# A change to a kernel

A Trainium2 kernel in raw Bass. Each change is traced through the code before it is run; then its result is given, and at the end why.

## The inputs

From the reference program:

~~~python
D_MODEL = 1024
BATCH = 1
SEQ = 512
DEPTH = 1
GRID_W = 64
D_MIX = D_MODEL
EPS = 1e-6
CONV_W = 256
CONV_K = 3
NA_HEADS = 4
NA_DH = 64
NA_W = NA_HEADS * NA_DH
NA_KH = 8
NA_KW = 16
GDN_HEADS = 4
GDN_DK = 128
GDN_DV = 128
GDN_W = GDN_HEADS * GDN_DV
GDN_CONV_K = 3
GDN_CHUNK = 64
GDN_QKV = 2 * GDN_HEADS * GDN_DK + GDN_W
IN_SPLITS = (CONV_W, CONV_W, CONV_W, NA_W, NA_W, NA_W, GDN_QKV, GDN_W, 2 * GDN_HEADS, 2 * GDN_HEADS)
D_IN = 3 * CONV_W + 3 * NA_W + GDN_QKV + GDN_W + 4 * GDN_HEADS
N_GROUPS = 4
EXPERTS_PER_GROUP = 8
N_EXPERTS = N_GROUPS * EXPERTS_PER_GROUP
TOP_K = 2
D_EXPERT = 512
MOE_BLOCK = 256
CHUNK = 64
GM_BLOCK = 128
GM_GROUP_DIM = 128
GM_WIDTH = D_MODEL
GM_GROUPS = GM_WIDTH // GM_GROUP_DIM
HG_DK = 128
HG_DV = 128
HG_HEADS = D_MODEL // 128
HG_KWIDTH = HG_HEADS * HG_DK
HG_WIDTH = HG_HEADS * HG_DV
HG_CHUNK = 16
D_FF = -((-8 * D_MODEL) // (3 * 256)) * 256
PLE_DIM = 256
ALPHA = (2.0 * DEPTH) ** 0.25
BETA = (8.0 * DEPTH) ** -0.25
def setup_inputs(seed=0):
    out = dict(first_inputs(seed))
    for name, value in second_inputs(seed + 1).items():
        if name != "x":
            out[name + "_2"] = value
    for name, value in third_inputs(seed + 2).items():
        if name != "x":
            out[name + "_3"] = value
    return out
def setup_inputs(seed=0):
    import zlib
    import numpy as np
    out = dict(_drawn_inputs(seed))
    spreads = {}
    factors = {'gdn_norm_w': 2.909,
     'router_group_b': 4.058,
     'router_expert_b': 3.47,
     'post_norm1_3': 8.0,
     'conv_b_3': 2.783,
     'conv_ln_g_3': 2.692,
     'conv_b_out_3': 2.743,
     'lambda_q1_3': 8.0,
     'lambda_k1_3': 6.316,
     'head_norm_3': 3.004,
     'pre_norm2_3': 2.756}
    for name, (base, spread) in spreads.items():
        noise = np.random.default_rng([zlib.crc32(name.encode()), seed]).standard_normal(out[name].shape)
        drawn = base * np.exp(spread * noise) if base else spread * noise
        out[name] = __import__('jax').numpy.asarray(drawn.astype(out[name].dtype))
    for name, factor in factors.items():
        out[name] = (out[name] * factor).astype(out[name].dtype)
    return out
~~~

## The kernel

This version passes the check below. Parts that the changes do not touch are left out, as marked.

~~~python
from contextlib import ExitStack
import concourse.bass as bass
from concourse import mybir
ALU = mybir.AluOpType
ACT = mybir.ActivationFunctionType
AX_X = mybir.AxisListType.X
F32 = mybir.dt.float32
R = mybir.dt.float32r
I32 = mybir.dt.int32
U32 = mybir.dt.uint32
P = 128
T = 512
TT = T // P
D = 1024
KD = D // P
# ... lines 16 to 18 left out
NA_H, NA_DH, GRID, NA_ROWS = 4, 64, 64, 8
RPB_H, RPB_W = 15, 31
GH, GD, GC = 4, 128, 64
GN = T // GC
N_EXP, D_EXP, EPG, N_GRP = 32, 512, 8, 4
CAP = 64
N_UNEVEN = 4
N_SPILL = (2 * T - N_EXP) // CAP
N_BLK = N_EXP + N_SPILL + 1
N_PAIR = N_BLK // 2
# ... lines 29 to 61 left out
CHAINS = {
# ... lines 63 to 78 left out
    "vector_a": (("small_set", 1), ("ada_summed_up", 1), ("ada_ready", 1), ("gdn_conved", 12), ("gate_t", 1), ("gate_g", 1), ("gate_done", 2), ("bias_ready", 8), ("y_conv", 2), ("na_scored", 8), ("ada_rest", 1), ("l2_done", 8),
                 ("g_diff", 8), ("scan_state", 14), ("gdn_sum", 4),
                 ("route_sub", 1), ("route_diff", 1), ("route_oh", 1), ("route_place", 1),
                 ("route_done", 1), ("x_moe", 8), ("lb_diff", 2), ("spatial", 4),
# ... lines 83 to 97 left out
def plan(w):
# ... lines 99 to 108 left out
    def cols(c0, n, step=512):
# ... lines 110 to 165 left out
    slot, places, held, loads = 0, RING, [None] * RING, [0] * RING
# ... lines 167 to 169 left out
    for i, g in enumerate(order):
# ... lines 171 to 177 left out
        loads[slot] += 1
        g.index, g.slot, g.load, g.held = i, slot, loads[slot], held[slot]
# ... lines 180 to 186 left out
RING = 4
def build(nc, w, out):
    L, order = plan(w)
    ctx = ExitStack()
    with ctx:
        sems = {}
        def sem(name):
            if name not in sems:
                sems[name] = ctx.enter_context(nc.semaphore(name))
            return sems[name]
        def signal(name):
            return sem(CHAIN_OF[name][0])
        def seen(name, value):
            chain, base = CHAIN_OF[name]
            return sem(chain), base + value
# ... lines 202 to 216 left out
        def parts(ap):
            for at, n, twin in twins[ap.tensor.name]:
                if at <= ap.offset < at + n:
                    return bass.AP(tensor=twin, offset=ap.offset - at, ap=[[n, P]] + [list(d) for d in ap.ap[1:]])
# ... lines 221 to 223 left out
        x = overlaid("x", [P, KD, T], [KD])
        h = overlaid("h", [P, KD, T], [KD])
        A = overlaid("A", [P, 48, T], [48 - PARTS_FROM], PARTS_FROM)
# ... lines 227 to 234 left out
        tok_rows = dram("tok_rows", [T, D])
# ... lines 236 to 241 left out
        def spread(ap, n, at=1):
            dims = [list(d) for d in ap.ap]
            return bass.AP(tensor=ap.tensor, offset=ap.offset, ap=dims[:at] + [[0, n]] + dims[at:])
# ... lines 245 to 255 left out
            def step(ins):
                eng.wait_ge(sem(name), then(ins, name))
            return step
        def weights_here(pe, g):
            pe.wait_ge(sem(f"ring_loaded{g.slot}"), 16 * g.load)
# ... lines 261 to 265 left out
        def project(pe, gs, rhs, first=None):
            for g in gs:
                weights_here(pe, g)
                for m in range(g.tiles):
                    tile = g.first_tile + m
                    bank_free(pe, tile)
                    for k in range(g.kt):
                        if first and g is gs[0] and m == 0:
                            first(k)
# ... lines 275 to 284 left out
        def project_deep(pe, gs, rhs):
            at, k_at = 0, 0
            for g in gs:
                last = g.tiles > 0
                weights_here(pe, g)
                first_tile = g.first_tile
                for m in range(4):
                    if k_at == 0:
                        bank_free(pe, first_tile + m)
                    for k in range(g.kt):
                        mm = pe.matmul(bank[(first_tile + m) % 4][:], ring_tile(g)[:, k, m * P:(m + 1) * P],
                                       rhs(k_at + k), start=(k_at + k == 0), stop=(last and k == g.kt - 1))
                    if last:
                        mm.then_inc(sem("tile_ready"), 1)
                if not last:
                    mm.then_inc(sem("partial_ready"), 1)
                k_at = 0 if last else k_at + g.kt
        class Slice:
            def __init__(self, g, m=None, k0=None):
                self.g, self.m, self.k0 = g, m, k0
                self.first = not m and not k0
# ... lines 306 to 337 left out
        def split_high(act, s, high, rhs=None, rhs_high=None):
            if s.before:
                act.wait_ge(sem(s.before.free[0]), s.before.free[1])
            if s.first:
                act.wait_ge(sem(f"ring_loaded{s.g.slot}"), 16 * s.g.load)
# ... lines 343 to 355 left out
        def project_begin(pe, slices, high, r_high, r_low, ready, first):
# ... lines 357 to 366 left out
            for i, s in enumerate(slices):
                tile, w_high = s.g.first_tile + s.m, s.shaped(high(s.q % 2))
                for k in range(s.g.kt):
                    if i == 0:
                        first(k)
# ... lines 372 to 374 left out
        def project_split(pe, slices, high, r_high, r_low, first=None, between=None, behind=None):
            for i, s in enumerate(slices):
# ... lines 377 to 380 left out
                for k in range(g.kt):
                    if i == 0 and first:
                        first(k)
# ... lines 384 to 390 left out
        def project_tokens_split(pe, slices, high, l_high, l_low, first):
            for i, s in enumerate(slices):
# ... lines 393 to 395 left out
                for t in range(TT):
# ... lines 397 to 399 left out
                    for k in range(2):
                        if g is slices[0].g and t == 0:
                            first(s.k0 + k)
# ... lines 403 to 409 left out
        def project_deep_split(pe, slices, high, r_high, r_low, start=True):
            for s in slices:
# ... lines 412 to 414 left out
                for m in range(4):
# ... lines 416 to 418 left out
                    for k in range(2):
                        t = slice(k * T, (k + 1) * T)
# ... lines 421 to 432 left out
        def read_tile(eng, tile, first=False):
            eng.wait_ge(sem("tile_ready"), tile + 1)
            if first and tile:
# ... lines 436 to 505 left out
        def norm_dve(dve, n, src, rstd, gain, dst, xc=None, ready=(), between=None,
                     centre=None, last=None, also=None):
# ... lines 508 to 520 left out
            if last:
                last()
# ... lines 523 to 531 left out
        W = lambda i: A[:, i, :]
# ... lines 533 to 544 left out
        def bias_loads(sp):
            for half in range(2):
                dst = bias[64 * half:64 * half + 64, :, 64 * half:64 * half + RPB_H * GRID]
                sp.dma_start(dst, w["na_bias"]).then_inc(sem("bias_in"), 16)
# ... lines 549 to 574 left out
        def ada_sum(dve, g, cond, step, ks=range(KD)):
            t = ring_tile(g)
            for k in ks:
                if k == 0:
                    dve.wait_ge(sem(f"ring_loaded{g.slot}"), 16 * g.load)
# ... lines 580 to 599 left out
        def ada_act(act, g, first=False):
            b = read_tile(act, g.first_tile, first)
# ... lines 602 to 619 left out
        late_high = lambda s: lambda slot: ring[:, 3, 2 * T * slot:2 * T * (slot + 1)]
# ... lines 621 to 698 left out
        def in_act(act):
# ... lines 700 to 707 left out
            for j, tile in enumerate(gdn_tiles):
                split(j + 4)
                if j == 9:
                    act.wait_ge(sem(f"ring_loaded{ab_in.slot}"), 16 * ab_in.load)
# ... lines 712 to 748 left out
        def conv3(dve, step, dst, src, taps):
            step(dve.tensor_scalar(dst, src, taps(1), None, ALU.mult))
            step(dve.scalar_tensor_tensor(dst[:, 1:T], src[:, 0:T - 1], taps(0), dst[:, 1:T], ALU.mult, ALU.add))
            return dve.scalar_tensor_tensor(dst[:, 0:T - 1], src[:, 1:T], taps(2), dst[:, 0:T - 1], ALU.mult, ALU.add)
# ... lines 753 to 804 left out
        probs2_t = lambda v, s: ring[:, 3, (2 * (v % 2) + s) * T:(2 * (v % 2) + s + 1) * T]
# ... lines 806 to 846 left out
        def na_dve(dve):
# ... lines 848 to 855 left out
            for v, (i, q) in enumerate(na_pairs):
# ... lines 857 to 860 left out
                for s in range(2):
                    ins = dve.scalar_tensor_tensor(na_biased(v)[:, s, :], score_bank(v, s)[:], NA_DH ** -0.5,
                                                   bias[:, 2 * i + s, at:at + T], ALU.mult, ALU.add)
# ... lines 864 to 907 left out
        def scratch(d, i):
# ... lines 909 to 912 left out
            return ring[:, 2 + d, i * T:(i + 1) * T]
# ... lines 914 to 955 left out
        def gdn_softplus_act(act):
            sp = tmp[:, 32:64]
            act.wait_ge(sem("rows_in"), 16)
            act.wait_ge(*seen("gate_t", 1))
            step = ordered(act, "gate_act")
            step(act.activation(sp, tmp[:, 0:32], ACT.Abs))
            step(act.activation(sp, sp, ACT.Exp, scale=-1.0))
            act.activation(sp, sp, ACT.Ln, bias=one).then_inc(signal("gate_softplus"), 1)
# ... lines 964 to 1267 left out
        out_high = lambda slot: ring[:, 3, (3 + 2 * slot) * T:(5 + 2 * slot) * T]
        MIXED = (0, 1, 2, 3, 12, 13, 14, 15)
        mixed_high = lambda k: ring[:, 2, (3 + k) * T:(4 + k) * T] if k < 4 else Hn(k)
# ... lines 1271 to 1302 left out
                step(dve.scalar_tensor_tensor(W(12 + j), W(12 + j), col("gdn_norm_w"), W(20 + j), ALU.mult, ALU.mult))
                dve.tensor_tensor(W(12 + j), W(12 + j), W(24 + j), ALU.mult).then_inc(signal("y_gdn"), 1)
                if j:
                    mixed_low(3 + j)
            mixed_low(7)
        def gdn_out_act(act):
            for j in range(GH):
                act.wait_ge(*seen("gdn_sum", j + 1))
                act.activation(W(16 + j), W(12 + j), ACT.Square).then_inc(signal("gdn_squared"), 1)
            act.preload_act_table(ACT.Ln)
            for j in range(GH):
                act.wait_ge(*seen("gdn_summed", j + 1))
                act.activation(W(20 + j), bank[4 + j][:], ACT.Ln, bias=eps, scale=1.0 / GD)\
                    .then_inc(sem("gdn_logged"), 1)
            act.wait_ge(sem("gdn_logged"), GH)
            for j in range(GH):
                act.activation(W(20 + j), W(20 + j), ACT.Exp, scale=-0.5).then_inc(signal("gdn_std"), 1)
            for j in range(GH):
                act.wait_ge(*seen("y_gdn", j + 1))
                high_of(act, mixed_high(4 + j), W(12 + j)).then_inc(sem("mixed_high"), 1)
        def gdn_out_pe(pe):
            pe.wait_ge(*seen("scan_out", 2 * GN))
            for j in range(GH):
                pe.wait_ge(*seen("gdn_squared", j + 1))
                pe.matmul(bank[4 + j][:], sq("ones"), W(16 + j), start=True, stop=True).then_inc(signal("gdn_summed"), 1)
        def out_pe(pe):
            project_split(pe, out_slices, out_high, mixed_high, lambda k: W(MIXED[k]),
                          first=lambda k: pe.wait_ge(sem("mixed_split"), k + 1),
                          behind=lambda k: norm_sum(pe, "n2", k, TMP))
            norm_sum(pe, "n2", KD - 1, TMP)
        def out_act(act):
            for j in range(KD):
                if j + 2 < len(out_slices):
                    split_high(act, out_slices[j + 2], out_high)
                act.wait_ge(sem("tile_read"), L["out"][0].first_tile + j + 1)
                norm_square(act, "n2", j, X(j), TMP)
        def add_gated(dve, gs, gate, n):
            for j, tile in enumerate(tiles_of(*gs)):
                if j + 2 < len(out_slices):
                    split_low(dve, out_slices[j + 2], out_high)
                b = read_tile(dve, tile, j == 0)
                dve.scalar_tensor_tensor(X(j), b[:], gate(j), X(j), ALU.mult, ALU.add)\
                    .then_inc(sem("tile_read"), 1)
        route_w = A[:, 32, 0:288].rearrange("p (k n) -> p k n", k=KD)
        grp8 = A[:, 33, 0:32]
        gmax8 = A[:, 33, 32:64]
        gidx8 = A[:, 33, 64:96].bitcast(U32)
        emax8 = A[:, 33, 96:128]
        eidx8 = A[:, 33, 128:160].bitcast(U32)
        gsel = A[:, 33, 160:176]
        gneg = A[:, 33, 176:192]
        gexp = A[:, 33, 192:208]
        gtop = A[:, 33, 208:212]
        gid = A[:, 33, 212:216]
        eid = A[:, 33, 216:224]
        r1 = A[:, 33, 224:228]
        r2 = A[:, 33, 228:232]
        gates = A[:, 33, 232:240]
        rank = A[:, 33, 240:248]
        over = A[:, 33, 248:256]
        slot_of = A[:, 33, 256:264]
        pos = A[:, 33, 264:272]
        up_to = A[:, 33, 272:280]
        tok_id = A[:, 33, 296:300]
        n_spill = A[:, 33, 304:336]
        spill_end = A[:, 33, 336:368]
        spill_start = A[:, 33, 368:400]
        by_rank = lambda i: A[:, 37, 32 * i:32 * i + 32]
        r_bonus, r_key, r_order, r_light, r_fold, r_extra, r_off, r_over, r_place = (by_rank(i) for i in range(9))
        of_expert = A[:, 37, 288:384]
        step64 = A[:, 37, 384:392]
        step128 = A[:, 37, 392:417]
        up128 = A[:, 38, 0:P]
        of_token = A[:, 38, P:P + 24]
        wide = A[:, 22:24, :].rearrange("p a n -> p (a n)")
# ... lines 1378 to 1383 stand in the diff
        ohs_before = A[:, 32, 288:448]
        table_f = A[:, 34, 400:448]
        table_i = A[0:1, 34, 448:496].bitcast(I32)
        oh = A[:, 35, 0:256]
        prod = A[:, 35, 256:512]
        slot_tok = A[:, 36, 0:N_PAIR].bitcast(U32)
        slot_cur = A[:, 36, 64:66].bitcast(U32)
        slot_pairs = A[:, 36, 128:128 + 2 * N_PAIR]
        slot_now = A[:, 36, 192:194]
        on_pos = lambda i: A[:, 42 + i // 4, (i % 4) * P:(i % 4 + 1) * P]
        on_both = lambda i: A[:, 40:42, i * 32:i * 32 + N_PAIR]
        logit_rows = A[0:36, 39, :]
        def tokens_pe(pe):
            pe.wait_ge(sem("route_in"), 32)
            for k in range(KD):
                pe.wait_ge(*norm_at("n2", "out", k + 1))
                mm = pe.matmul(bank[5][0:36, :], route_w[:, k, :], Hn(k), start=(k == 0), stop=(k == KD - 1))
            mm.then_inc(sem("logit_rows"), 1)
            for i in range(2 * TT):
                if i == 1:
                    pe.wait_ge(sem("logit_rows_here"), 1)
                    for t in range(TT):
                        mm = pe.transpose(bank[4][:, 36 * t:36 * t + 36], logit_rows[:, t * P:(t + 1) * P],
                                          sq("ident")[0:36, 0:36])
                    mm.then_inc(sem("logits_here"), 1)
                if i >= 2:
                    pe.wait_ge(sem("tok_rows_ready"), i - 1)
                for k in range(4):
                    kk = 4 * (i % 2) + k
                    mm = pe.transpose(bank[6 + i % 2][:, k * P:(k + 1) * P], Hn(kk)[:, (i // 2) * P:(i // 2 + 1) * P],
                                      sq("ident"))
                mm.then_inc(signal("tok_turned"), 1)
            pe.wait_ge(*seen("route_oh", 1))
            pe.matmul(bank[4][:, 0:160], sq("ones"), ohs_before, start=True, stop=False)
            mm = pe.matmul(bank[4][:, 0:128], sq("before"), ohs, start=False, stop=True)
            mm.then_inc(signal("route_cum"), 1)
            pe.wait_ge(*seen("route_place", 1))
            for i in range(2 * TT):
                mm = pe.matmul(bank[5][:, 0:2 * N_PAIR], on_pos(i), on_both(i), start=(i == 0), stop=(i == 2 * TT - 1))
            mm.then_inc(signal("slot_tokens"), 1)
        def tokens_act(act):
            act.wait_ge(*seen("y_gdn", GH))
            rw = A[:, 32, 0:288].rearrange("p (k n) -> p k n", k=KD)
            act.dma_start(rw[:, :, 0:4], w["router_group_w"].rearrange("(k p) n -> p k n", p=P))\
                .then_inc(sem("route_in"), 16)
            act.dma_start(rw[:, :, 4:36], w["router_expert_w"].rearrange("(k p) n -> p k n", p=P))\
                .then_inc(sem("route_in"), 16)
        def tokens_act2(act):
            act.wait_ge(sem("logit_rows"), 1)
            act.activation(logit_rows, bank[5][0:36, :], ACT.Copy).then_inc(sem("logit_rows_here"), 1)
            for i in range(2 * TT):
                if i == 5:
                    act.wait_ge(*seen("route_sub", 1))
                    act.activation(gexp, gexp, ACT.Exp).then_inc(signal("route_exp"), 1)
                act.wait_ge(*seen("tok_turned", i + 1))
                act.activation(W(i), bank[6 + i % 2][:], ACT.Copy).then_inc(sem("tok_rows_ready"), 1)
            act.wait_ge(sem("tok_rows_ready"), 2 * TT)
            act.dma_start(tok_rows.rearrange("(t p) n -> p t n", p=P),
                          A[:, 0:8, :].rearrange("p (t a) n -> p t (a n)", t=TT)).then_inc(sem("tok_out"), 16)
            act.wait_ge(*seen("route_diff", 1))
            act.activation(r1, r1, ACT.Exp).then_inc(signal("route_exp"), 1)
        def route_dve(dve):
            step = ordered(dve, "route_dve")
            iota = square_iota
            dve.tensor_scalar(step64, iota[:, 0:8], float(CAP), None, ALU.mult)
            dve.tensor_scalar(step128, iota[:, 0:N_PAIR + 1], float(P), None, ALU.mult)
            dve.tensor_scalar(up128, iota, float(P), None, ALU.subtract)
            step(dve.tensor_scalar(r_bonus, iota[:, 0:32], -1.0, None, ALU.mult))
            for i, far in enumerate((1.0, -1.0)):
                dve.memset(r_bonus[:, i:i + 1], far * 2.0 ** 20)
            for t in range(TT):
                step(dve.tensor_scalar(tok_id[:, t:t + 1], part_id[:, 0:1], float(P * t), None, ALU.add))
            dve.wait_ge(sem("logits_here"), 1)
            raw = bank[4][:, 0:144].rearrange("p (t n) -> p t n", t=TT)
            rg, re = row("router_group_b", 4), row("router_expert_b", 32)
# ... lines 1459 to 1479 left out
                s8 = slice(8 * t, 8 * t + 8)
                step(dve.max(emax8[:, s8], el[:, 32 * t:32 * t + 32]))
                step(dve.max_index(eidx8[:, s8], emax8[:, s8], el[:, 32 * t:32 * t + 32]))
            step(dve.tensor_copy(eid.rearrange("p (t n) -> p t n", t=TT), t4(eidx8)[:, :, 0:2]))
            dve.tensor_tensor(r1, t4(emax8)[:, :, 1], t4(emax8)[:, :, 0], ALU.subtract).then_inc(signal("route_diff"), 1)
            e32 = lambda ap: ap.rearrange("p (s n) -> p s n", n=32)
            step(dve.tensor_tensor(e32(oh), spread(iota[:, 0:32], 8), spread(eid, 32, at=2), ALU.is_equal))
            ohk = oh.rearrange("p (t k n) -> p t k n", t=TT, k=2)
            step(dve.tensor_tensor(t4(ohs), ohk[:, :, 0, :], ohk[:, :, 1, :], ALU.add))
            ob = lambda t: ohs_before[:, 32 * t:32 * t + 32]
            oc = lambda t: ohs[:, 32 * t:32 * t + 32]
            dve.memset(ob(0), 0.0)
            step(dve.tensor_copy(ob(1), oc(0)))
            for t in range(2, TT):
                step(dve.tensor_tensor(ob(t), ob(t - 1), oc(t - 1), ALU.add))
            dve.tensor_tensor(ob(TT), ob(TT - 1), oc(TT - 1), ALU.add).then_inc(signal("route_oh"), 1)
            dve.wait_ge(*seen("route_exp", 2))
            step(dve.tensor_scalar(r2, r1, 1.0, None, ALU.add))
            step(dve.reciprocal(r2, r2))
            step(dve.tensor_tensor(gates[:, 0:4], r2, gtop, ALU.mult))
            step(dve.tensor_tensor(gates[:, 4:8], gates[:, 0:4], r1, ALU.mult))
            dve.wait_ge(*seen("route_cum", 1))
            pk = prod.rearrange("p (t k n) -> p t k n", t=TT, k=2)
            for k in range(2):
                step(dve.tensor_tensor(pk[:, :, k, :], ohk[:, :, k, :], t4(bank[4][:, 0:128]), ALU.mult))
            step(dve.tensor_reduce(rank, e32(prod), AX_X, ALU.add))
            cnt = bank[4][:, 128:160]
            step(dve.scalar_tensor_tensor(r_key, cnt, 32.0, r_bonus, ALU.mult, ALU.add))
            step(dve.tensor_tensor(e32(wide), spread(r_key, 32), spread(r_key, 32, at=2), ALU.is_gt))
            step(dve.tensor_reduce(r_order, e32(wide), AX_X, ALU.add))
            step(dve.tensor_scalar(r_light, r_order, 15.5, None, ALU.is_gt))
            step(dve.tensor_scalar(r_fold, r_order, -1.0, 15.5, ALU.mult, ALU.add))
            step(dve.scalar_tensor_tensor(r_fold, r_order, 15.5, r_fold, ALU.subtract, ALU.max))
            step(dve.tensor_scalar(r_extra, r_fold, 15.0 - N_UNEVEN, CAP / 2.0, ALU.is_gt, ALU.mult))
            step(dve.scalar_tensor_tensor(r_extra, r_fold, 15.0, r_extra, ALU.is_lt, ALU.mult))
            step(dve.scalar_tensor_tensor(r_off, r_extra, float(CAP), r_light, ALU.add, ALU.mult))
            step(dve.scalar_tensor_tensor(r_over, r_light, 2.0 * CAP, r_extra, ALU.mult, ALU.add))
            base, away, above = (of_expert[:, 32 * i:32 * i + 32] for i in range(3))
            step(dve.scalar_tensor_tensor(above, r_off, -2.0, r_over, ALU.mult, ALU.add))
            step(dve.scalar_tensor_tensor(base, r_fold, -float(P), r_off, ALU.mult, ALU.add))
            step(dve.scalar_tensor_tensor(r_over, cnt, float(CAP), above, ALU.subtract, ALU.subtract))
            step(dve.tensor_tensor(prod.rearrange("p (e n) -> p e n", n=8), spread(r_over, 8, at=2), spread(step64, 32),
                                   ALU.is_gt))
            step(dve.tensor_reduce(n_spill, prod.rearrange("p (e n) -> p e n", n=8), AX_X, ALU.add))
            step(dve.tensor_tensor_scan(spill_end, sq("ones")[:, 0:32], n_spill, 0.0, ALU.mult, ALU.add))
            step(dve.tensor_tensor(spill_start, spill_end, n_spill, ALU.subtract))
            step(dve.scalar_tensor_tensor(away, spill_start, float(CAP), above, ALU.mult, ALU.subtract))
            step(dve.tensor_tensor(away, away, base, ALU.subtract))
            each = wide[:, 0:768].rearrange("p (s a n) -> p s a n", s=8, a=3)
            step(dve.tensor_tensor(each, spread(e32(oh), 3, at=2),
                                   spread(of_expert.rearrange("p (a n) -> p a n", a=3), 8), ALU.mult))
            got = of_token.rearrange("p (s a) -> p s a", s=8)
            step(dve.tensor_reduce(got, each, AX_X, ALU.add))
            step(dve.scalar_tensor_tensor(over, rank, float(CAP), got[:, :, 2], ALU.subtract, ALU.is_ge))
            step(dve.tensor_tensor(over, over, got[:, :, 1], ALU.mult))
            step(dve.scalar_tensor_tensor(slot_of, rank, 15.5 * P, got[:, :, 0], ALU.add, ALU.add))
            step(dve.tensor_tensor(slot_of, slot_of, over, ALU.add))
            reach = reached.rearrange("p (s n) -> p s n", s=8)
            step(dve.tensor_tensor(reach, spread(slot_of, N_PAIR + 1, at=2), spread(step128, 8), ALU.is_ge))
            step(dve.tensor_reduce(up_to, reach, AX_X, ALU.add))
            step(dve.scalar_tensor_tensor(pos, up_to, -float(P), slot_of, ALU.mult, ALU.add))
            pair_all = A[:, 40, 0:256].rearrange("p (i n) -> p i n", i=2 * TT)[:, :, 0:N_PAIR]
            gate_all = A[:, 41, 0:256].rearrange("p (i n) -> p i n", i=2 * TT)[:, :, 0:N_PAIR]
            by_kind = lambda ap: ap.rearrange("p (t k) n -> p t k n", k=2)
            dve.tensor_tensor(A[:, 42:44, :].rearrange("p a n -> p (a n)").rearrange("p (i n) -> p i n", n=P),
                              spread(up128, 2 * TT), spread(pos, P, at=2), ALU.is_equal)
            step(dve.tensor_tensor(pair_all, reach[:, :, 0:N_PAIR], reach[:, :, 1:N_PAIR + 1], ALU.subtract))
            for k in range(2):
                step(dve.tensor_tensor(by_kind(gate_all)[:, :, k, :], by_kind(pair_all)[:, :, k, :],
                                       spread(gates[:, 4 * k:4 * k + 4], N_PAIR, at=2), ALU.mult))
            tok2 = spread(spread(tok_id, 2, at=2), N_PAIR, at=3)
            dve.tensor_tensor(by_kind(pair_all), by_kind(pair_all), tok2, ALU.mult).then_inc(signal("route_place"), 1)
            step(dve.scalar_tensor_tensor(r_place, r_fold, -2.0, r_light, ALU.mult, ALU.add))
            step(dve.tensor_scalar(r_place, r_place, float(N_EXP - 1), None, ALU.add))
            step(dve.tensor_scalar(n_pairs, iota[:, 0:8], 2.0, None, ALU.mult))
# ... lines 1555 to 1560 stand in the diff
            dve.tensor_copy(slot_tok, bank[5][:, 0:N_PAIR]).then_inc(signal("route_done"), 1)
            dve.wait_ge(*seen("route_done", 1))
            row0 = lambda ap: ap[0:1]
            e32w = row0(wide).rearrange("p (s n) -> p s n", n=32)
            step(dve.tensor_tensor(e32w, spread(row0(iota)[:, 0:32], 32, at=2), spread(row0(r_place), 32), ALU.is_equal))
            step(dve.tensor_tensor(e32w, e32w, spread(row0(iota)[:, 0:32], 32), ALU.mult))
            step(dve.tensor_reduce(row0(table_f)[:, 0:32], e32w, AX_X, ALU.add))
            e32s = row0(wide)[:, 0:512].rearrange("p (s n) -> p s n", n=32)
            step(dve.tensor_tensor(e32s, spread(row0(iota)[:, 0:16], 32, at=2), spread(row0(spill_end), 16), ALU.is_ge))
            step(dve.tensor_reduce(row0(table_f)[:, 32:48], e32s, AX_X, ALU.add))
            step(dve.tensor_scalar(row0(table_f), row0(table_f), float(N_EXP - 1), None, ALU.min))
            dve.tensor_copy(table_i, row0(table_f)).then_inc(sem("route_table"), 1)
        moe_w = lambda s, i: (ring[:, i, :] if s == 0 and i < 3 else
                              ring[:, 3, :] if i == 0 else
                              A[:, 8 * (i - 1):8 * i, :].rearrange("p a n -> p (a n)"))
        rows_in = A[:, 16:18, :].rearrange("p a n -> p (a n)")
        rows_t = A[:, 20:22, :].rearrange("p a n -> p (a n)")
        moe_y_hi = A[:, 28:30, :].rearrange("p a n -> p (a n)")
# ... lines 1579 to 1587 stand in the diff
        def moe_sync(sp):
            mats = [w[f"expert_w{i}"].rearrange(f"e (p k) n -> e p (k n)", p=P) for i in (1, 3, 2)]
            def load(j, s, e):
                sp.dma_start(moe_w(s, j), e).then_inc(sem(f"moe_w{j}{s}"), 16)
            sp.wait_ge(sem("tile_ready"), L["out"][-1].first_tile + 4)
            for s, j in ((0, 0), (1, 0), (0, 1), (0, 2), (1, 2)):
# ... lines 1594 to 1608 stand in the diff
            pool.sem_inc(sem("moe_rows_turned"), 1)
            with pool.Fori(0, n) as i:
                pool.wait_ge(sem("moe_rows_turned"), i + 1)
                pool.tensor_copy(slot_cur[:, 0:1], slot_tok[:, bass.ds(i, 1)]).then_inc(sem("moe_idx"), 1)
                pool.wait_ge(sem("moe_idx"), i + 1)
                pool.sem_inc(sem("moe_gathers"), 1)
                pool.indirect_dma_start(rows_in, None, tok_rows, bass.IndirectOffsetOnAxis(ap=slot_cur[:, 0:1], axis=0))\
                    .then_inc(sem("moe_rows"), 16)
        def moe_pe(pe):
            n = pairs(pe)
            pe.wait_ge(*seen("slot_tokens", 1))
            pe.sem_inc(sem("moe_comb"), 8)
            def comb(i, outs):
                if outs[0] == 0:
                    pe.wait_ge(sem("moe_y_lo"), i)
                for o in outs:
                    pe.wait_ge(sem("moe_added"), 8 * i + o)
                    c, out = slice(o * P, (o + 1) * P), bank[COMB_BANK[o % 4]][:]
                    pe.matmul(out, parts(moe_y_hi[:, c]), parts(slot_hot), start=True, stop=False)
                    pe.matmul(out, parts(moe_y_lo[:, c]), parts(slot_hot), start=False, stop=True)\
                        .then_inc(sem("moe_comb"), 1)
            def rows_turn(i):
                pe.wait_ge(sem("moe_rows"), 16 * i + 16)
                pe.wait_ge(sem("moe_rows_t"), i + 1)
# ... lines 1633 to 1648 stand in the diff
                pe.wait_ge(sem("moe_added"), 8 * i)
                for f in range(4):
                    mm = pe.transpose(head(bank[6][:], f), hid[:, f:D_EXP:4], sq("ident"))
                mm.then_inc(sem("moe_hid_turned"), 1)
                pe.wait_ge(sem("moe_hid_t"), i)
                pe.wait_ge(sem("moe_added"), 8 * i + 2)
                for s in range(2):
                    pe.wait_ge(sem(f"moe_w2{s}"), 16 * i)
                wt = [moe_w(s, 2).rearrange("p (f n) -> p f n", f=4) for s in range(2)]
                for h_ in range(2):
                    for f in range(4):
                        for s, own_ in shares:
                            mm = pe.matmul(bank[h_][own_, :], hid_t[:, f * P + own_.start:f * P + own_.stop],
# ... lines 1662 to 1677 stand in the diff
            with pe.Fori(N_UNEVEN + 2, n) as i:
                pair(i, EVEN, EVEN)
            down(n, EVEN)
            comb(n, range(KD))
        gain_mean = lambda k: A[:, 18 + k // 4, (k % 4) * P:(k % 4 + 1) * P]
        rstd3, square3 = W(42), W(43)
        def moe_dve(dve):
            n = pairs(dve)
            dve.sem_inc(sem("moe_hid"), 1)
            dve.sem_inc(sem("moe_added"), 11)
            for k in range(KD):
                dve.tensor_scalar(gain_mean(k), sq("mean"), col("final_norm_w", k), None, ALU.mult)
            for c in range(TT):
                ins = dve.tensor_scalar(head(token_row, c), sq("iota"), float(P * c), None, ALU.add)
            ins.then_inc(sem("moe_token"), 1)
            dve.wait_ge(sem("moe_token"), 1)
            def gate(i):
                dve.wait_ge(sem("moe_silu"), i + 1)
                dve.wait_ge(sem("moe_upped"), i + 1)
                dve.tensor_tensor(hid, gate_act, bank[5][:], ALU.mult).then_inc(sem("moe_hid"), 1)
            def hid_copy(i):
                dve.wait_ge(sem("moe_hid_turned"), i)
                dve.tensor_copy(hid_t, bank[6][:]).then_inc(sem("moe_hid_t"), 1)
            def outward(i):
                hid_copy(i)
                dve.wait_ge(sem("moe_comb"), 8 * i)
                dve.tensor_copy(slot_now, slot_pairs[:, bass.ds(2 * i - 2, 2)]).then_inc(sem("moe_now"), 1)
                dve.wait_ge(sem("moe_now"), i)
                dve.tensor_scalar(parts(slot_hot), token_row, slot_now[:, 0:1], None, ALU.is_equal)
                dve.wait_ge(sem("moe_y_hi"), i)
                for c in range(2):
                    s = slice(c * T, (c + 1) * T)
                    ins = dve.scalar_tensor_tensor(parts(moe_y_lo[:, s]), bank[c][:], slot_now[:, 1:2],
                                                   parts(moe_y_hi[:, s]), ALU.mult, ALU.subtract)
                ins.then_inc(sem("moe_y_lo"), 1)
            def add(i, outs, last=False):
                for o in outs:
                    dve.wait_ge(sem("moe_comb"), 8 * i + (o + 1))
                    dve.scalar_tensor_tensor(X(o), bank[COMB_BANK[o % 4]][:], mod[:, 40 + o:41 + o], X(o),
                                             ALU.mult, ALU.add).then_inc(sem("moe_added"), 1)
                    if last:
                        dve.wait_ge(sem("moe_added"), 8 * i + (o + 4))
                        dve.sem_inc(signal("x_moe"), 1)
            gate(0)
            with dve.Fori(1, n) as i:
                outward(i)
                add(i, range(4))
                gate(i)
                add(i, range(4, KD))
            outward(n)
            add(n, range(KD), last=True)
        def moe_act(act):
            n = pairs(act)
            act.sem_inc(sem("moe_rows_t"), 1)
            def rows_copy(i):
                act.wait_ge(sem("moe_rows_turned"), i + 2)
                for c in range(2):
                    ins = act.activation(rows_t[:, c * T:(c + 1) * T], bank[2 + c][:], ACT.Copy)
                ins.then_inc(sem("moe_rows_t"), 1)
            def silu(i):
                act.wait_ge(sem("moe_gated"), i + 1)
                act.wait_ge(sem("moe_hid"), i + 1)
                act.activation(gate_act, bank[4][:], ACT.Silu).then_inc(sem("moe_silu"), 1)
            def out(i):
                act.wait_ge(sem("moe_downed"), i)
                act.wait_ge(sem("moe_now"), i)
                for c in range(2):
                    ins = act.activation(parts(moe_y_hi[:, c * T:(c + 1) * T]), bank[c][:], ACT.Copy, scale=slot_now[:, 1:2])
                ins.then_inc(sem("moe_y_hi"), 1)
            rows_copy(0)
            silu(0)
            with act.Fori(1, n) as i:
                rows_copy(i)
                out(i)
# ... lines 1752 to 1765 left out
        def block1_sync(sp):
            sp.dma_start(vecs[:, 0:N_COLS], w["vectors"]).then_inc(sem("vectors_in"), 16)
            load_weights(sp, order[:1])
            sp.dma_start(x[:, :, :], w["x"]).then_inc(sem("x_in"), 16)
            load_weights(sp, order[1:8])
            bias_loads(sp)
            load_weights(sp, order[8:L["out"][-1].index + 1])
            moe_sync(sp)
        def load_weights(sp, gs):
            for g in gs:
                if g.held:
                    name, v = g.held.release
                    sp.wait_ge(sem(name), v)
                if g.also:
                    name, v = g.also
                    sp.wait_ge(sem(name) if isinstance(name, str) else name, v)
                sp.dma_start(ring_tile(g), g.src).then_inc(sem(f"ring_loaded{g.slot}"), 16)
# ... lines 1783 to 1898 left out
        def row_of(name, n, at=0):
            src = w["rows2"]
            return bass.AP(tensor=src.tensor, offset=src.offset + ROW2[name] + at, ap=[[0, P], [1, n]])
# ... lines 1902 to 1938 left out
        def gmlp_pe(pe):
# ... lines 1940 to 1954 left out
            project_split(pe, wa_slices, gm_high, y_high, lambda k: W(8 + k),
                          first=lambda k: pe.wait_ge(sem("y_a_split"), k + 1))
# ... lines 1957 to 2053 left out
        def hg_own(j, i):
            return ring[:, L["i2"][j % 2].slot, i * T:(i + 1) * T]
# ... lines 2056 to 2058 left out
        hg_levels = lambda j: ring[:, L["i2"][j % 2].slot, 2 * T:5 * T]
# ... lines 2060 to 2134 left out
        def hg_pe(pe):
            project_split(pe, fq_slices, fqi_high, X, Hn, first=lambda k: pe.wait_ge(*seen("x0_moved", k + 1)))
            project_tokens_split(pe, i_slices, fqi_high, X, Hn, lambda k: None)
            pe.wait_ge(*seen("x0_whole", KD))
            def scores(j):
# ... lines 2140 to 2143 left out
                for i, span in enumerate(SPANS):
                    for at in range(0, T, span):
# ... lines 2146 to 2191 left out
            project_split(pe, wb_slices, wbo_high, lambda k: W(8 + k), lambda k: W(24 + k),
                          first=lambda k: pe.wait_ge(sem("y_b_split"), k + 1))
            project_split(pe, wo_slices, wbo_high, lambda k: W(16 + k), W,
                          first=lambda k: pe.wait_ge(sem("merged_split"), k + 1), behind=lambda k: wo_mean(pe, k))
# ... lines 2196 to 2397 left out
        def ffn2_act(act):
# ... lines 2399 to 2407 left out
            for n, i in enumerate(FFN):
# ... lines 2409 to 2419 left out
                ada_act(act, L[f"ada3{2 * n + 1}"][0], first=True)
# ... lines 2421 to 2496 left out
        def block2_dve(dve):
# ... lines 2498 to 2513 left out
            norm_dve(dve, "ln0", X, W(46), lambda k: col("ln0_g_2", k), X, xc=X,
                     ready=(norm_at("n3", "squared", KD),), centre=centre, between=variance,
                     last=lambda: step(dve.tensor_tensor(W(46), W(46), rstd3, ALU.mult)), also=x0_split)
# ... lines 2517 to 2528 left out
        def block2_sync(sp):
            sp.wait_ge(sem("moe_written"), 1)
            load_weights(sp, order[L["v2"][0].index:])
# ... lines 2532 to 2542 left out
        att_rows = lambda q: ring[:, 2, 4 * T:6 * T] if q % 2 else h[:, 6:8, :].rearrange("p a n -> p (a n)")
# ... lines 2544 to 2568 left out
        in3_high = lambda slot: ring[:, 2, 2 * T * slot:2 * T * (slot + 1)]
        in3_x_high = lambda k: ring[:, 3, k * T:(k + 1) * T]
        conv_sq, conv_r = (lambda i: ring[:, 2, (4 + i) * T:(5 + i) * T]), ring[:, 2, 6 * T:7 * T]
# ... lines 2572 to 2575 left out
        coo_high = lambda slot: ring[:, 2, 2 * T * slot:2 * T * (slot + 1)]
        conv_high = lambda k: ring[:, 3, k * T:(k + 1) * T]
# ... lines 2578 to 2645 left out
        def in3_dve(dve):
# ... lines 2647 to 2649 left out
            def conv(n):
                for at in range(done[0], min(done[0] + n, TAPS)):
# ... lines 2652 to 2657 left out
                    else:
                        ins = dve.scalar_tensor_tensor(y[:, i:T], u[:, 0:T - i], tap, y[:, i:T], ALU.mult, ALU.add)
# ... lines 2660 to 2699 left out
        EARLY, LATE = slice(0, (TT - 1) * P), slice((TT - 1) * P, T)
# ... lines 2701 to 2918 left out
        def out3_pe(pe):
            project_split(pe, wo3_slices, coo_high, lambda k: W(8 + k), W,
                          first=lambda k: pe.wait_ge(sem("merged3_split"), 5 + k // 4),
# ... lines 2922 to 3040 left out
        def final_sync(sp):
            for i in range(2 * TT):
                sp.wait_ge(sem("final_copied"), i + 1)
                sp.dma_start(out.rearrange("b (t p) (c n) -> t p c (b n)", p=P, c=2)[i % TT][:, i // TT, :], W(i))\
                    .then_inc(sem("stored"), 16)
            sp.wait_ge(sem("stored"), 16 * 2 * TT)
# ... lines 3047 to 3053 left out
        def _(sp):
            for f in sync_program:
                f(sp)
# ... lines 3057 to 3072 left out
def squares():
# ... lines 3074 to 3078 left out
    pair = lambda a, b: np.concatenate([a, b], axis=1)
# ... lines 3080 to 3084 left out
    m = {
        "ident": s == c, "ones": s >= 0 * c, "mean": (s >= 0 * c) / D,
        "inc_f": chunk & (c >= s), "inc_b": chunk & (c <= s), "str_f": chunk & (c > s), "str_b": chunk & (c < s),
        "gdn_f": pair(c64 >= s64, near64 & (c64 > s64)), "gdn_b": pair(c64 <= s64, near64 & (c64 < s64)),
        "gdn_far": pair(~near64 & (c64 > s64), ~near64 & (c64 < s64)), "gdn_id": pair(c64 == s64, c64 < 0 * s64),
# ... lines 3090 to 3094 left out
def window_mask():
    import numpy as np
    c, k = np.arange(GRID)[:, None], np.arange(GRID)[None, :]
    first = np.clip(c - 8, 0, GRID - 16)
    return np.tile(np.where((k >= first) & (k < first + 16), 0.0, -BIG).astype(np.float32), (2, 1))
# ... lines 3100 to 3105 left out
def rope_tables():
# ... lines 3107 to 3109 left out
    ang = (np.arange(T, dtype=np.float32)[None, :] * np.tile(inv, 4)[:, None]).astype(np.float32)
    keep = np.broadcast_to((np.arange(T) % HC != 0).astype(np.float32), (P, T))
# ... lines 3112 to 3116 left out
def swapped_heads(w3):
    import numpy as np
    cols = np.arange(w3.shape[1])
    for first in (2048 + 512, 3072 + 512):
        cols[first:first + 512] = cols[first:first + 512].reshape(4, 2, 64)[:, ::-1].reshape(-1)
    return np.ascontiguousarray(w3[:, cols])
def lay_out(inputs):
# ... lines 3124 to 3128 left out
    arrays["x"] = np.ascontiguousarray(np.asarray(inputs["x"])[0].T.reshape(KD, P, T).transpose(1, 0, 2))
    arrays["na_bias"] = na_bias(np.asarray(inputs["na_rpb"])[0])
    arrays["vectors"] = np.ascontiguousarray(
        np.concatenate([np.asarray(inputs[n]).reshape(-1, P) for n, _ in VECTORS]).T)
# ... lines 3133 to 3139 left out
def kernel(**inputs):
# ... lines 3141 to 3146 left out
    out = nc.dram_tensor("out_x", (1, T, D), F32, kind="ExternalOutput").ap()
# ... lines 3148 to 3150 left out
~~~

## The check

Each version is built for the chip and then run in the instruction-level simulator with its race detector on. The run must end, and the outputs must be finite and agree with the reference within bounds. A version can fail by a data race, a semaphore race, a deadlock, NaN or inf, wrong values, a read of memory that it has not written, or a refusal by the build. The simulator fills memory that was never written with NaN and refuses most reads of bytes that still belong to an earlier tile.

## Change 1, to the kernel above

~~~diff
--- before.py
+++ after.py
@@ -1378,6 +1378,7 @@
         reached = A[:, 38, 160:360]
         n_pairs = A[:, 33, 400:408]
         pairs_i = A[0:1, 33, 416:417].bitcast(I32)
+        last_pair_i = A[0:1, 33, 417:418].bitcast(I32)
         logits = A[:, 34, 0:144]
         el = A[:, 34, 144:272]
         ohs = A[:, 34, 272:400]
@@ -1555,6 +1556,7 @@
             step(dve.tensor_scalar(n_pairs, n_pairs, spill_end[:, 31:32], None, ALU.is_lt))
             step(dve.tensor_reduce(rank[:, 0:1], n_pairs, AX_X, ALU.add))
             step(dve.tensor_scalar(pairs_i, rank[0:1, 0:1], float(N_EXP // 2), None, ALU.add))
+            step(dve.tensor_scalar(last_pair_i, rank[0:1, 0:1], float(N_EXP // 2 - 1), None, ALU.add))
             dve.wait_ge(*seen("slot_tokens", 1))
             step(dve.tensor_copy(slot_pairs.rearrange("p (i c) -> p c i", c=2),
                                  bank[5][:, 0:2 * N_PAIR].rearrange("p (c i) -> p c i", c=2)))
@@ -1579,9 +1581,10 @@
         moe_y_lo = A[:, 30:32, :].rearrange("p a n -> p (a n)")
         slot_hot, token_row = W(25), W(27)
         COMB_BANK = (6, 0, 1, 7)
+        moe_first = lambda s: (h[:, :, :] if s == 0 else A[:, 38:46, :]).rearrange("p a n -> p (a n)")
         EVEN = ((0, slice(0, CAP)), (1, slice(CAP, P)))
         UNEVEN = tuple((i // 3, slice(32 * i, 32 * i + 32)) for i in range(4))
-        hid, gate_act, hid_t = W(24), W(26), W(41)
+        hid, gate_act, hid_t = W(24), W(26), W(23)
         def pairs(eng):
             eng.wait_ge(*seen("route_done", 1))
             return eng.value_load(pairs_i, min_val=N_EXP // 2, max_val=N_PAIR)
@@ -1594,15 +1597,32 @@
                 load(j, s, mats[j][s])
             sp.wait_ge(sem("tok_out"), 16)
             load(1, 1, mats[1][1])
-            n = pairs(sp)
+            sp.wait_ge(*seen("route_done", 1))
+            last = sp.value_load(last_pair_i, min_val=N_EXP // 2 - 1, max_val=N_PAIR - 1)
             sp.wait_ge(sem("route_table"), 1)
-            with sp.Fori(1, n) as i:
-                es = [sp.value_load(table_i[:, bass.ds(2 * i + s, 1)], min_val=0, max_val=N_EXP - 1)
-                      for s in range(2)]
-                for j in range(3):
-                    sp.wait_ge(sem(f"moe_{('gated', 'upped', 'downed')[j]}"), i)
-                    for s in range(2):
-                        load(j, s, mats[j][bass.ds(es[s], 1), :, :].rearrange("e p n -> (e p) n"))
+            def experts(i):
+                return [sp.value_load(table_i[:, bass.ds(2 * i + s, 1)], min_val=0, max_val=N_EXP - 1)
+                        for s in range(2)]
+            def matrix(j, e):
+                return mats[j][bass.ds(e, 1), :, :].rearrange("e p n -> (e p) n")
+            def loads(j, es, after):
+                sp.wait_ge(sem(f"moe_{('gated', 'upped', 'downed')[j]}"), after)
+                for s in range(2):
+                    load(j, s, matrix(j, es[s]))
+            es = experts(1)
+            for s in range(2):
+                sp.dma_start(moe_first(s), matrix(0, es[s])).then_inc(sem(f"moe_first{s}"), 16)
+            loads(0, experts(2), 1)
+            loads(1, es, 1)
+            loads(2, es, 1)
+            with sp.Fori(2, last) as i:
+                es = experts(i)
+                loads(1, es, i)
+                loads(2, es, i)
+                loads(0, experts(i + 1), i + 1)
+            es = experts(last)
+            loads(1, es, last)
+            loads(2, es, last)
         def moe_pool(pool):
             n = pairs(pool)
             pool.wait_ge(sem("tok_out"), 16)
@@ -1633,16 +1653,16 @@
                 for k in range(KD):
                     mm = pe.transpose(bank[2 + k // 4][:, (k % 4) * P:(k % 4 + 1) * P], rows_in[:, k:D:KD], sq("ident"))
                 mm.then_inc(sem("moe_rows_turned"), 1)
-            def into(i, j, shares):
+            def into(i, j, shares, weights=moe_w, loaded=None):
                 if j == 0:
                     pe.wait_ge(sem("moe_rows_t"), i + 2)
                     pe.wait_ge(sem("moe_hid"), i + 1)
                 for s in range(2):
-                    pe.wait_ge(sem(f"moe_w{j}{s}"), 16 * i + 16)
+                    pe.wait_ge(*(loaded(s) if loaded else (sem(f"moe_w{j}{s}"), 16 * i + 16 * j)))
                 for k in range(KD):
                     for s, own_ in shares:
                         mm = pe.matmul(bank[4 + j][own_, :], rows_t[:, k * P + own_.start:k * P + own_.stop],
-                                       moe_w(s, j)[:, k * T:(k + 1) * T], start=(k == 0), stop=(k == KD - 1))
+                                       weights(s, j)[:, k * T:(k + 1) * T], start=(k == 0), stop=(k == KD - 1))
                 mm.then_inc(sem(("moe_gated", "moe_upped")[j]), 1)
             def down(i, shares):
                 pe.wait_ge(sem("moe_hid"), i + 1)
@@ -1662,16 +1682,16 @@
                                            wt[s][:, f, h_ * T:(h_ + 1) * T], start=(f == 0), stop=(f == 3))
                 mm.then_inc(sem("moe_downed"), 1)
             rows_turn(0)
-            into(0, 0, EVEN)
+            into(0, 0, EVEN, loaded=lambda s: (sem(f"moe_w0{s}"), 16))
             into(0, 1, EVEN)
-            def pair(i, last, this):
+            def pair(i, last, this, **first):
                 rows_turn(i)
                 down(i, last)
-                into(i, 0, this)
+                into(i, 0, this, **first)
                 comb(i, range(4))
                 into(i, 1, this)
                 comb(i, range(4, KD))
-            pair(1, EVEN, UNEVEN)
+            pair(1, EVEN, UNEVEN, weights=lambda s, j: moe_first(s), loaded=lambda s: (sem(f"moe_first{s}"), 16))
             with pe.Fori(2, N_UNEVEN + 1) as i:
                 pair(i, UNEVEN, UNEVEN)
             pair(N_UNEVEN + 1, UNEVEN, EVEN)
~~~

### Trace

1. The hunks in order.
 - Layout: `last_pair_i` names A[0:1,33,417] as int32.
 - `route_dve`: one added `tensor_scalar` writes it, from rank[0:1,0:1] + 15.
 - Buffers: `moe_first(0)` is all of h and `moe_first(1)` is A tiles 38 to 45. `hid_t` moves from W(41) to W(23).
 - `moe_sync`: takes `last` instead of n, loads pair 1's gate matrices into `moe_first` under `moe_first0/1`, and loads later gate matrices one pair ahead.
 - `into`: new `weights` and `loaded` arguments; the default wait becomes `16 * i + 16 * j`.
 - PE calls: pair 0's gate waits for 16, and pair 1's gate reads `moe_first`.

2. Is `last_pair_i` free, legal and complete? The printed names in tile 33 from column 400 up are n_pairs 400:408 and pairs_i 416:417, so column 417 is nobody's. The operand form equals that of `pairs_i`: an fp32 value written to int32, exact at this size. It goes through `step`, whose wait precedes the next DVE instruction. `route_done` is raised by a later DVE copy, and SP runs `sp.wait_ge(*seen("route_done", 1))` before the `value_load`. With N_SPILL = (1024-32)//64 = 15, N_BLK is 48 and N_PAIR 24, so n is 16 to 24 and last is 15 to 23, matching min_val and max_val.

3. Do the table indices stay in bounds? `table_i` has 48 words. The loop `sp.Fori(2, last)` ends at i = last-1, at most 22. `experts(i + 1)` then reads words 46 and 47. `experts(last)` at 23 reads the same two words. The old loop reached i = 23, the same limit. `route_table` is awaited before any of these reads.

4. Does each expert matrix reach the right pair? The preamble gives pair 1's gate to `moe_first`, pair 2's gate to `moe_w(s,0)`, and pair 1's up and down to their own buffers. Trip i = 2 loads pair 2's up and down, then pair 3's gate. A middle trip, i = 8, loads pair 8's up and down and pair 9's gate. The last trip i = last-1 loads the gate of `last`; the tail adds its up and down. Every pair 0 to n-1 gets three matrices per side, with no extra and no missing one.

5. Do the counts agree? `moe_w0s` is 16 after the initial load, 32 for pair 2, 48 for pair 3, so 16*i. The default j=0 wait is 16*i: pair 2 waits 32. Pair 0 overrides it with 16, and pair 1 uses `moe_first{s}` at 16. For `moe_w1s`, pair 0 has 16 and pair 1 has 32, against 16*i + 16. `down(i)` uses pair i-1 and waits `16 * i`: down(1) 16, down(2) 32. `**first` goes only to `into(i, 0, ...)`, so pair 1's up matrix still comes from `moe_w`.

6. Can a load overwrite a matrix in use? `moe_gated` becomes i+1 after pair i's gate matmuls. Pair 2's gate load waits gated >= 1, so pair 0 is done; pair 1 never reads that buffer. Pair 3's load waits gated >= 3, so pair 2 is done. In general `loads(0, experts(i + 1), i + 1)` replaces pair i's gate after its last read. Up loads wait upped >= i, meaning pair i-1 is finished. Down loads wait downed >= i, meaning down(i) has read pair i-1. The increments sit on the matmuls, which complete in program order.

7. Can two DMAs in flight fill one count? The Trainium skill, "DMA: Bandwidth & Descriptors", warns that sharing a semaphore lets a later DMA's engine increments satisfy an earlier wait. Here each further load on `moe_w0s` follows a gated count that PE reached only after the earlier full count. The up and down streams have the same closure. `moe_first0` and `moe_first1` carry one DMA each.

8. Does the order of SP's waits close a cycle? PE in pair i raises downed to i, then gated to i+1, then upped to i+1. SP in trip i waits upped i, downed i, gated i+1. Pair i's gate was issued in trip i-1 behind gated i, already reached in pair i-1. Its up load needs only upped i, and down(i)'s matrix was issued in trip i-1 behind downed i-1. For i = 2, down(2) needs the preamble's load, which waits downed 1 from down(1). At the tail, up and down wait for `last`, reached in pairs last-1 and last. No cycle appears.

9. Is h free when the DMA writes it? Its printed late readers are the logit matmuls and the sixteen-half transposes of `Hn`. ACT copies each turned group after `tok_turned`, and issues the tok_rows DMA after `tok_rows_ready` 8. SP waits `tok_out` 16 before the new DMA, so all eight transpose groups (not sixteen halves, as named above) and the earlier matmuls are over. The norm writes were awaited by PE through `norm_at("n2", "out", k + 1)`.

10. Are tiles 38 to 45 free? up128 and reached (38) are read by DVE before `route_place`. logit_rows (39) is turned before `logits_here`. on_both (40, 41) and on_pos (42, 43) are read by PE up to `slot_tokens`. DVE waits for that before `route_done`, and SP waits for `route_done`. DVE work after it in `route_dve` uses tiles 22, 23, 33, 34, 37 and the iota. Tiles 44 and 45 have no printed reader at this time; some n2 scratch definitions are left out.

11. Do later users of these regions meet pair 1's reads? rstd3 and square3 are W(42) and W(43), for the norm after the experts. Their input comes through `x_moe`, raised after `moe_comb`, which PE increments long after pair 1's gate. Later h writers have the same path. PE itself waits the full 16 before its reads, so the DMA is ordered too.

12. Does the new `hid_t` collide? W(23) is the upper half of `wide`, 22:24. `wide` is used by `route_dve`, last by a stepped `tensor_reduce`; `hid_copy(1)` runs on DVE afterwards. The printed MoE buffers in tiles 16 to 31 are rows_in 16:18, gain_mean 18:20, rows_t 20:22, hid 24, slot_hot 25, gate_act 26, token_row 27 and y 28:32. Tile 23 is alone. For reuse, `hid_copy(i+1)` waits `moe_hid_turned` i+1, behind down(i)'s matmuls in PE order. Leaving W(41) is required, since pair 1's DMA now covers it.

13. Are shapes and operands legal? h and A[:,38:46] each flatten to [128, 4096], as does a ring slot; the column slices k*512 match. Weights from plain A already serve as moving operands in `moe_w(1,1)`, and h comes from the same `overlaid` helper. No SBUF is added. Two semaphore names are added; the total cannot be formed from the printed lines. SP also holds more loaded values, and the register limit is not shown.

14. Weighing: no printed line yields a fault. The riskiest new access is the early DMA into h and tiles 38 to 45. The `tok_out` wait closes h, and `route_done`, which follows `slot_tokens`, closes tiles 38 to 43. Remaining doubt lies in the semaphore total, SP's registers and unseen users of tiles 44 and 45. The version is expected to pass.

Verdict before the run: it passes the check (chance of passing: 82 in 100).

### Result

The version passed the check. It also gave the right result on a Trainium2 chip.

## Why change 1 passed

A near version failed with a data race:

~~~text
RaceCondition: Single-core race (core 0)
WRITE(A) without proper synchronization with prior op WRITE(A) that updates moe_first1 to 16, but this WRITE only waited on moe_first1 >= 0. The prior op is SDMA packets on HWDGE queue of SP (qSPDynamicHW) engines 0,1,2,3,4,5,6,7,8,9,10,11,12,13,14,15 (#33 on engine 0).
Prior Instruction I-142 :  SP DMACopy out=[dt.float32@A_set+19456:[[24576, 128], [1, 4096]], R64[SP_bcreg0_lo:SP_bcreg0_hi]] in=[dt.float32@in_expert_w1_set:R[SP_tmp_140][[4096, 128], [1, 4096]], R64[SP_bcreg0_lo:SP_bcreg0_hi]] queue=qSPDynamicHW mode=Copy oob_is_err=True cce_op=AluOpType.bypass single_packet=False ant_dge_precooked=True  update:S[moe_first1]+=16
[cut]
~~~

From that version to this one:

~~~diff
--- before.py
+++ after.py
@@ -1585,5 +1585,5 @@
         EVEN = ((0, slice(0, CAP)), (1, slice(CAP, P)))
         UNEVEN = tuple((i // 3, slice(32 * i, 32 * i + 32)) for i in range(4))
-        hid, gate_act, hid_t = W(24), W(26), W(41)
+        hid, gate_act, hid_t = W(24), W(26), W(23)
         def pairs(eng):
             eng.wait_ge(*seen("route_done", 1))
~~~

The change could most easily have broken at the early DMA into `moe_first(1)`, which is `A[:, 38:46, :]`. The near version's message names that destination: offset 19456 = 38 × 512, length 4096 = 8 × 512, so tiles 38 to 45. Its only differing line kept `hid_t` at W(41), elements 20992 to 21503, inside that range.

The second write is cut from the message. The one differing line moves `hid_t`, and its only printed writer is `dve.tensor_copy(hid_t, bank[6][:])`, run first in `hid_copy(1)`. It waits for `moe_hid_turned`, which PE raises inside `down(1, ...)`, before `into(1, 0, ...)` waits for `moe_first1`. So nothing had ordered the DVE write after the DMA, which matches "only waited on moe_first1 >= 0". It could also overwrite pair 1's gate weights before PE reads them.

`hid_t = W(23)` removes the overlap. Tile 23 is the upper half of `wide`, whose last use in `route_dve` comes before `hid_copy(1)` on the same engine, behind a `step`. Before the change W(41) was safe because no expert DMA reached tiles 38 to 45.

The code and the message decide it: a write to bytes that a DMA fills must be ordered before the DMA is issued or after its completion, or use other bytes.

The trace in hindsight. Step 12 decided the risk: "Leaving W(41) is required, since pair 1's DMA now covers it", and it checked the new place against `wide` and the other expert buffers. Step 9 first wrote "sixteen-half transposes" and corrected itself to eight groups, as `range(2 * TT)` gives. Steps 4 to 8 recount correctly, among them the gate count 16*i from pair 2 on. Steps 9, 10, 11 and 13 leaned on left-out lines: other users of h and of tiles 44 and 45, the semaphore total and SP's registers. The pass settles that the build accepts the semaphores and registers, and that the simulator finds no conflicting user of those tiles.

To carry over. When a prefetch DMA is given scratch tiles that seem idle, list every buffer inside its full span, and check that each write to one is ordered either before the DMA is issued or behind a wait that follows its completion, even when the writing engine never reads the loaded data.
